# MLA-branch attention: probability transposes moved from TensorE to the planes/send/join DMA path, with a deeper head pipeline and new staging space

A Trainium2 kernel in Tile, reviewed for correctness before it was run.

## The reference

~~~python
import math
import jax, jax.numpy as jnp
from jax import lax
import numpy as np
D_MODEL = 2048
BATCH = 1
SEQ = 256
DEPTH = 1
CHUNK = 64
LEFT_CHUNKS = 8
BAND = (LEFT_CHUNKS + 1) * CHUNK
MEM_LEN = 256
A_HEADS = 16
A_HEAD_DIM = 64
A_WIDTH = A_HEADS * A_HEAD_DIM
MAX_REL = 128
B_HEADS = 16
QK_NOPE = 128
QK_ROPE = 64
V_HEAD = 128
Q_LORA = 512
KV_LORA = 512
ROPE_THETA = 10000.0
B_WIDTH = B_HEADS * V_HEAD
Q_BLOCK = 128
X_HEADS = 4
X_HEAD_DIM = D_MODEL // X_HEADS
D_FF = 5504
N_BRANCH = 2
IN_SPLITS = (A_WIDTH, 2 * A_WIDTH, 3 * A_WIDTH, 3 * A_WIDTH + Q_LORA,
             3 * A_WIDTH + Q_LORA + KV_LORA + QK_ROPE)
IN_COLS = 3 * A_WIDTH + Q_LORA + KV_LORA + QK_ROPE + N_BRANCH * D_MODEL
ALPHA = (2.0 * DEPTH) ** 0.25
BETA = (8.0 * DEPTH) ** -0.25
LN_EPS = 1e-5
RMS_EPS = 1e-6
NEG_INF = -1e30
kernel_name = 'hybrid_chunked_mla_macaron_deepnorm'
def layer_norm(x, g, b):
    xf = x.astype(jnp.float32)
    mu = xf.mean(-1, keepdims=True)
    var = jnp.square(xf - mu).mean(-1, keepdims=True)
    y = (xf - mu) * lax.rsqrt(var + LN_EPS) * g.astype(jnp.float32) + b.astype(jnp.float32)
    return y.astype(x.dtype)
def rms_norm(x, g):
    xf = x.astype(jnp.float32)
    y = xf * lax.rsqrt(jnp.square(xf).mean(-1, keepdims=True) + RMS_EPS) * g.astype(jnp.float32)
    return y.astype(x.dtype)
def swiglu_ffn(x, w_in, w_out):
    g, u = jnp.split(x @ w_in, 2, axis=-1)
    return (jax.nn.silu(g) * u) @ w_out
def rope_tables(seq_len, dim):
    inv = 1.0 / (ROPE_THETA ** (jnp.arange(0, dim, 2, dtype=jnp.float32) / dim))
    ang = jnp.arange(seq_len, dtype=jnp.float32)[:, None] * inv[None, :]
    return jnp.cos(ang)[:, None, :], jnp.sin(ang)[:, None, :]
def apply_rope(x, cos, sin):
    x1, x2 = jnp.split(x.astype(jnp.float32), 2, axis=-1)
    return jnp.concatenate([x1 * cos - x2 * sin, x2 * cos + x1 * sin], axis=-1).astype(x.dtype)
def chunked_relbias_attention(q, k, v, rel_bias):
    b, s, h, d = q.shape
    nc = s // CHUNK
    qc = q.reshape(b, nc, CHUNK, h, d)
    def band(t):
        tc = t.reshape(b, nc, CHUNK, h, d)
        tp = jnp.pad(tc, ((0, 0), (LEFT_CHUNKS, 0), (0, 0), (0, 0), (0, 0)))
        return jnp.concatenate([tp[:, j:j + nc] for j in range(LEFT_CHUNKS + 1)], axis=2)
    kb, vb = band(k), band(v)
    scores = jnp.einsum('bcqhd,bckhd->bchqk', qc, kb).astype(jnp.float32) / math.sqrt(d)
    qi = jnp.arange(CHUNK)[:, None]
    kj = jnp.arange(BAND)[None, :]
    dist = LEFT_CHUNKS * CHUNK + qi - kj
    idx = jnp.clip(dist, -MAX_REL, MAX_REL) + MAX_REL
    bias = rel_bias.astype(jnp.float32)[:, idx]
    key_chunk = jnp.arange(nc)[:, None] - LEFT_CHUNKS + kj // CHUNK
    valid = key_chunk >= 0
    scores = jnp.where(valid[None, :, None, None, :], scores + bias[None, None], NEG_INF)
    p = jax.nn.softmax(scores, axis=-1).astype(v.dtype)
    o = jnp.einsum('bchqk,bckhd->bcqhd', p, vb)
    return o.reshape(b, s, h * d)
def mla_attention(q_lat, kv_lat, q_a_norm, w_q_b, kv_a_norm, w_kv_b, cos, sin):
    b, s, _ = q_lat.shape
    c_q = rms_norm(q_lat, q_a_norm)
    q = (c_q @ w_q_b).reshape(b, s, B_HEADS, QK_NOPE + QK_ROPE)
    q_nope, q_pe = jnp.split(q, [QK_NOPE], axis=-1)
    q = jnp.concatenate([q_nope, apply_rope(q_pe, cos, sin)], axis=-1)
    c_kv, k_pe = jnp.split(kv_lat, [KV_LORA], axis=-1)
    c_kv = rms_norm(c_kv, kv_a_norm)
    kv = (c_kv @ w_kv_b).reshape(b, s, B_HEADS, QK_NOPE + V_HEAD)
    k_nope, v = jnp.split(kv, [QK_NOPE], axis=-1)
    k_pe = apply_rope(k_pe[:, :, None, :], cos, sin)
    k = jnp.concatenate([k_nope, jnp.broadcast_to(k_pe, (b, s, B_HEADS, QK_ROPE))], axis=-1)
    scale = (QK_NOPE + QK_ROPE) ** -0.5
    nb = s // Q_BLOCK
    q_blocks = jnp.moveaxis(q.reshape(b, nb, Q_BLOCK, B_HEADS, QK_NOPE + QK_ROPE), 1, 0)
    key_chunk = jnp.arange(s) // CHUNK
    def block(args):
        qb, start = args
        sc = jnp.einsum('bqhd,bkhd->bhqk', qb, k).astype(jnp.float32) * scale
        q_chunk = (start + jnp.arange(Q_BLOCK)) // CHUNK
        allowed = key_chunk[None, :] <= q_chunk[:, None]
        sc = jnp.where(allowed[None, None], sc, NEG_INF)
        p = jax.nn.softmax(sc, axis=-1).astype(v.dtype)
        return jnp.einsum('bhqk,bkhd->bqhd', p, v)
    starts = jnp.arange(nb, dtype=jnp.int32) * Q_BLOCK
    o = lax.map(block, (q_blocks, starts))
    return jnp.moveaxis(o, 0, 1).reshape(b, s, B_WIDTH)
def hybrid_mixer(u, w_in, gate_bias, rel_bias, q_a_norm, w_q_b, kv_a_norm, w_kv_b,
                 w_o_a, w_o_b, w_out, cos, sin):
    b, s, _ = u.shape
    proj = u @ w_in
    qa, ka, va, q_lat, kv_lat, gates = jnp.split(proj, list(IN_SPLITS), axis=-1)
    shp = (b, s, A_HEADS, A_HEAD_DIM)
    y_a = chunked_relbias_attention(qa.reshape(shp), ka.reshape(shp), va.reshape(shp), rel_bias) @ w_o_a
    y_b = mla_attention(q_lat, kv_lat, q_a_norm, w_q_b, kv_a_norm, w_kv_b, cos, sin) @ w_o_b
    g = jax.nn.sigmoid((gates + gate_bias).astype(jnp.float32)).astype(u.dtype)
    g_a, g_b = jnp.split(g, 2, axis=-1)
    return (g_a * y_a + g_b * y_b) @ w_out
def memory_cross_attention(h, mem, mem_ln_g, mem_ln_b, w_xq, w_xkv, w_xo):
    b, s, _ = h.shape
    m_len = mem.shape[1]
    m = layer_norm(mem, mem_ln_g, mem_ln_b)
    q = (h @ w_xq).reshape(b, s, X_HEADS, X_HEAD_DIM)
    kv = (m @ w_xkv).reshape(b, m_len, 2, X_HEADS, X_HEAD_DIM)
    k, v = kv[:, :, 0], kv[:, :, 1]
    sc = jnp.einsum('bqhd,bkhd->bhqk', q, k).astype(jnp.float32) / math.sqrt(X_HEAD_DIM)
    p = jax.nn.softmax(sc, axis=-1).astype(v.dtype)
    o = jnp.einsum('bhqk,bkhd->bqhd', p, v).reshape(b, s, D_MODEL)
    return o @ w_xo
def setup_inputs(seed: int = 0) -> dict:
    key = jax.random.key(seed)
    ks = iter(jax.random.split(key, 40))
    def nrm(shape, scale):
        return jax.random.normal(next(ks), shape, jnp.float32) * scale
    def gain(shape):
        return 1.0 + nrm(shape, 0.02)
    L, D = DEPTH, D_MODEL
    x = nrm((BATCH, SEQ, D), 1.0)
    mem = nrm((BATCH, MEM_LEN, D), 1.0)
    ffn1_w_in = nrm((L, D, 2 * D_FF), D ** -0.5)
    ffn1_w_out = nrm((L, D_FF, D), BETA * D_FF ** -0.5)
    ln_ffn1_g = gain((L, D))
    ln_ffn1_b = nrm((L, D), 0.02)
    w_in = jnp.concatenate([
        nrm((L, D, 2 * A_WIDTH), D ** -0.5),
        nrm((L, D, A_WIDTH), BETA * D ** -0.5),
        nrm((L, D, Q_LORA + KV_LORA + QK_ROPE), D ** -0.5),
        nrm((L, D, N_BRANCH * D), D ** -0.5),
    ], axis=-1)
    gate_bias = nrm((L, N_BRANCH * D), 0.02)
    rel_bias = nrm((L, A_HEADS, 2 * MAX_REL + 1), 0.3)
    q_a_norm = gain((L, Q_LORA))
    w_q_b = nrm((L, Q_LORA, B_HEADS * (QK_NOPE + QK_ROPE)), Q_LORA ** -0.5)
    kv_a_norm = gain((L, KV_LORA))
    kv_scale = jnp.concatenate([jnp.ones((QK_NOPE,), jnp.float32), jnp.full((V_HEAD,), BETA, jnp.float32)])
    w_kv_b = (nrm((L, KV_LORA, B_HEADS, QK_NOPE + V_HEAD), KV_LORA ** -0.5) * kv_scale
              ).reshape(L, KV_LORA, B_HEADS * (QK_NOPE + V_HEAD))
    w_o_a = nrm((L, A_WIDTH, D), BETA * A_WIDTH ** -0.5)
    w_o_b = nrm((L, B_WIDTH, D), BETA * B_WIDTH ** -0.5)
    w_out = nrm((L, D, D), BETA * D ** -0.5)
    ln_mix_g = gain((L, D))
    ln_mix_b = nrm((L, D), 0.02)
    mem_ln_g = gain((L, D))
    mem_ln_b = nrm((L, D), 0.02)
    w_xq = nrm((L, D, D), D ** -0.5)
    xkv_scale = jnp.array([1.0, BETA], jnp.float32)[:, None, None]
    w_xkv = (nrm((L, D, 2, X_HEADS, X_HEAD_DIM), D ** -0.5) * xkv_scale).reshape(L, D, 2 * D)
    w_xo = nrm((L, D, D), BETA * D ** -0.5)
    ln_x_g = gain((L, D))
    ln_x_b = nrm((L, D), 0.02)
    ffn2_w_in = nrm((L, D, 2 * D_FF), D ** -0.5)
    ffn2_w_out = nrm((L, D_FF, D), BETA * D_FF ** -0.5)
    ln_ffn2_g = gain((L, D))
    ln_ffn2_b = nrm((L, D), 0.02)
    return {'x': x, 'mem': mem,
            'ffn1_w_in': ffn1_w_in, 'ffn1_w_out': ffn1_w_out, 'ln_ffn1_g': ln_ffn1_g, 'ln_ffn1_b': ln_ffn1_b,
            'w_in': w_in, 'gate_bias': gate_bias, 'rel_bias': rel_bias,
            'q_a_norm': q_a_norm, 'w_q_b': w_q_b, 'kv_a_norm': kv_a_norm, 'w_kv_b': w_kv_b,
            'w_o_a': w_o_a, 'w_o_b': w_o_b, 'w_out': w_out, 'ln_mix_g': ln_mix_g, 'ln_mix_b': ln_mix_b,
            'mem_ln_g': mem_ln_g, 'mem_ln_b': mem_ln_b, 'w_xq': w_xq, 'w_xkv': w_xkv, 'w_xo': w_xo,
            'ln_x_g': ln_x_g, 'ln_x_b': ln_x_b,
            'ffn2_w_in': ffn2_w_in, 'ffn2_w_out': ffn2_w_out, 'ln_ffn2_g': ln_ffn2_g, 'ln_ffn2_b': ln_ffn2_b}
def reference(x, mem, ffn1_w_in, ffn1_w_out, ln_ffn1_g, ln_ffn1_b,
              w_in, gate_bias, rel_bias, q_a_norm, w_q_b, kv_a_norm, w_kv_b,
              w_o_a, w_o_b, w_out, ln_mix_g, ln_mix_b,
              mem_ln_g, mem_ln_b, w_xq, w_xkv, w_xo, ln_x_g, ln_x_b,
              ffn2_w_in, ffn2_w_out, ln_ffn2_g, ln_ffn2_b):
    cos, sin = rope_tables(x.shape[1], QK_ROPE)
    h = x
    for l in range(DEPTH):
        h = layer_norm(ALPHA * h + 0.5 * swiglu_ffn(h, ffn1_w_in[l], ffn1_w_out[l]), ln_ffn1_g[l], ln_ffn1_b[l])
        mix = hybrid_mixer(h, w_in[l], gate_bias[l], rel_bias[l], q_a_norm[l], w_q_b[l], kv_a_norm[l],
                           w_kv_b[l], w_o_a[l], w_o_b[l], w_out[l], cos, sin)
        h = layer_norm(ALPHA * h + mix, ln_mix_g[l], ln_mix_b[l])
        xa = memory_cross_attention(h, mem, mem_ln_g[l], mem_ln_b[l], w_xq[l], w_xkv[l], w_xo[l])
        h = layer_norm(ALPHA * h + xa, ln_x_g[l], ln_x_b[l])
        h = layer_norm(ALPHA * h + 0.5 * swiglu_ffn(h, ffn2_w_in[l], ffn2_w_out[l]), ln_ffn2_g[l], ln_ffn2_b[l])
    return h
_drawn_inputs = setup_inputs
def setup_inputs(seed=0):
    import zlib
    import numpy as np
    out = dict(_drawn_inputs(seed))
    spreads = {}
    factors = {'ln_ffn1_g': 2.826,
     'ln_ffn1_b': 2.689,
     'gate_bias': 8.0,
     'rel_bias': 8.0,
     'q_a_norm': 8.0,
     'w_q_b': 4.834,
     'kv_a_norm': 8.0,
     'w_kv_b': 3.293,
     'w_o_a': 3.795,
     'w_o_b': 3.805,
     'w_out': 2.71,
     'ln_mix_g': 2.884,
     'ln_mix_b': 2.84,
     'mem_ln_g': 8.0,
     'mem_ln_b': 30.789,
     'ln_x_g': 2.864,
     'ln_x_b': 2.792,
     'ln_ffn2_g': 7.638,
     'ln_ffn2_b': 7.952}
    for name, (base, spread) in spreads.items():
        noise = np.random.default_rng([zlib.crc32(name.encode()), seed]).standard_normal(out[name].shape)
        drawn = base * np.exp(spread * noise) if base else spread * noise
        out[name] = __import__('jax').numpy.asarray(drawn.astype(out[name].dtype))
    for name, factor in factors.items():
        out[name] = (out[name] * factor).astype(out[name].dtype)
    return out
~~~

## The kernel before

This version passed the check below.

Parts that the change does not touch are left out, as marked.

~~~python
import math
from contextlib import ExitStack, nullcontext
import concourse.bass as bass
import concourse.tile as tile
from concourse import mybir
from concourse.masks import make_identity
from concourse._compat import with_exitstack
F32 = mybir.dt.float32
F32R = mybir.dt.float32r
I32 = mybir.dt.int32
U16 = mybir.dt.uint16
AF = mybir.ActivationFunctionType
ALU = mybir.AluOpType
AX = mybir.AxisListType
PSUM = bass.MemoryType.PSUM
P = 128
S = 256
D = 2048
KT = D // P
D_FF = 5504
NF = D_FF // P
NG = D_FF // 512
F_SPLIT = (24, 19)
SUMS_IN = {2: ("X0", 0), 4: ("X0", 1), 6: None}
AT_FIRST = 4, 6
SUMS_OUT = ({3: ("X1", 0), 5: ("X1", 1), 7: ("X0", 0), 9: ("X0", 1)},
            {3: ("X1", 0), 5: ("X1", 1), 7: ("X0", 0)})
SUMS_YB = {4: ("T0", 0), 6: ("T0", 1), 2: None}
AT_YB = (2, 4, 6), (4, 6)
SUMS_XV = {4: ("H5", 0), 6: ("H5", 1), 2: None}
SUMS_XO = {2: None, 4: ("H2", 0), 6: ("H2", 1)}
AT_XV = (4, 6), (2, 4, 6)
SUM_HOME = ("X2", "X3"),
A_HEADS, A_DIM = 16, 64
B_HEADS, NOPE, ROPE, V_DIM = 16, 128, 64, 128
X_HEADS, X_DIM = 4, 512
LORA = 512
MAX_REL = 128
ALPHA = 2.0 ** 0.25
LN_EPS = 1e-5
RMS_EPS = 1e-6
NEG = -1e30
MAGIC = 0x5F3759DF
UNITS = 2
SOON, NEAR, LATE = 400, 100, -400
WARM = 9
HEADS = ("H4", "H5", "X2", "X3")
PASSES = ((0, 0), (0, 1), (1, 0))
VEC = {}
# ... lines 50 to 57 left out
N_VEC = _n
GB = ["ln_ffn1", "ln_mix", "ln_x", "ln_ffn2"]
# ... lines 60 to 72 left out
class Kernel:
    def __init__(self, ctx, tc, t, out):
        self.tc, self.nc, self.t, self.out = tc, tc.nc, t, out
        def pool(name, bufs=1, **kw):
            return ctx.enter_context(tc.tile_pool(name=name, bufs=bufs, **kw))
# ... lines 78 to 94 left out
    def block(self, tag, shape=(P, 8, S), dt=F32):
        return self.blocks.tile(list(shape), dt, tag=tag, name=self.name(tag))
    def act(self, tags):
        return Act([self.block(g, (P, 4, 2, S), F32R) for g in tags])
    def w2(self, shape=(P, 512), dt=F32):
        return self.work.tile(list(shape), dt, tag="w2", bufs=6, name=self.name("w2"))
    def w1(self, shape=(P, S), dt=F32):
        return self.work.tile(list(shape), dt, tag="w1", bufs=6, name=self.name("w1"))
    def sm(self, tag, n, dt=F32, bufs=None):
        return self.small.tile([P, n], dt, tag=tag, name=self.name(tag), **({"bufs": bufs} if bufs else {}))
    def mm_tile(self):
        return self.ps_mm.tile([P, 512], F32, tag="mm", name=self.name("mm"))
    def at_tile(self):
        return self.ps_at.tile([P, 512], F32, tag="at", name=self.name("at"))
# ... lines 109 to 112 left out
    def prio(self, offset):
        return self.tc.high_priority(offset=offset) if offset else nullcontext()
    def collect(self, build, *args):
        kept, self.items = self.items, []
        build(*args)
        got, self.items = self.items, kept
        return got
    def weave(self, main, side, prio=SOON):
        for i in range(len(main) + 1):
            for f in side.get(i, ()):
# ... lines 123 to 290 left out
    def ln_begin(self, n=4):
        return self.small.tile([P, 5, 6], F32, tag="bn", name=self.name("bn"))[:, :n, :]
# ... lines 293 to 333 left out
    def ln_steps(self, ln, st, x):
# ... lines 335 to 345 left out
        return steps
    def gb_apply(self, i, h, qs=range(4)):
        nc = self.nc
        for q in qs:
# ... lines 350 to 357 left out
    def setup(self):
# ... lines 359 to 362 left out
        self.vecs = self.const.tile([P, N_VEC], F32, name="vecs")
        self.ident = self.const.tile([P, P], F32, name="ident")
        make_identity(nc, self.ident)
        self.mask = self.const.tile([P, 3 * P], F32, name="mask")
        nc.gpsimd.memset(self.mask, 0.0)
        self.mask_out(self.mask)
        self.krope = self.const.tile([P, 2, S], F32, name="krope")
        nc.gpsimd.memset(self.krope, 0.0)
        self.h = [self.res.tile([P, D], F32, tag=f"h{i}", name=f"h{i}") for i in range(2)]
# ... lines 372 to 374 left out
    def start(self):
        nc, t = self.nc, self.t
        xT = self.act(["T0", "T1", "T2", "T3"])
        warm = self.at_tile()
        for _ in range(WARM):
            nc.tensor.matmul(warm[:, :P], self.ones, self.ones, start=True, stop=True)
        ps, qs, fx = self.group_tiles(0), {}, {}
        xr = self.block("H0", (P, KT // 2, S)), self.block("H1", (P, KT // 2, S))
        v = [xr[k // 4][:, k % 4 * 2:k % 4 * 2 + 2, :] for k in range(KT // 2)]
        def x_load(q, k, step=2):
# ... lines 385 to 387 left out
        for k in range(KT // 2):
            raw = self.raw_tile()
            src = t["ffn1_w_in"][0, :, k * 2048:(k + 1) * 2048]
            n = (512, 1024, 2048)[min(k, 2)]
            for c in range(0, 2048, n):
                nc.sync.dma_start(raw[:, c:c + n], src[:, c:c + n])
# ... lines 394 to 403 left out
            if k in AT_FIRST:
                if not qs:
                    qs.update((a, self.group_tile(1)) for a in range(4))
                self.forms_step(fx, SUMS_IN, k, lambda: xT, False)()
                t4 = self.weight_sums(raw, 512, self.block("H5", (P, 2048)))
                w = self.halves(raw[:, 512:], *self.unit()), self.halves(
                    t4, *(self.block(g, (P, 2048), F32R) for g in SUM_HOME[0]))
                self.mm_sums(ps, qs, w, 512, xT, fx[k], 2 * k, k == AT_FIRST[0], k == AT_FIRST[-1])
                continue
# ... lines 413 to 418 left out
    def load_rest(self):
        nc, t = self.nc, self.t
        with self.tc.issue_after(self.last_load.ins):
            for tt in range(2):
                nc.sync.dma_start(self.h[tt], t["x"][tt])
# ... lines 424 to 428 left out
    def raw_tile(self):
        return self.wraw.tile([P, 2048], F32, tag="raw", name=self.name("raw"))
    def unit(self):
        return (self.whi.tile([P, 2048], F32R, tag="hi", name=self.name("hi")),
                self.wlo.tile([P, 2048], F32R, tag="lo", name=self.name("lo")))
    def ffn(self, tag, xT, st, first=None, steps=None, late=None, before=None, tags=None):
# ... lines 435 to 438 left out
        for half, nf in enumerate(F_SPLIT):
# ... lines 440 to 442 left out
            for g in range(-(-nf // 4)):
                j, n = f0 // 4 + g, min(4, nf - 4 * g)
                qs, ps = {}, {}
                if j == 2 and first is not None:
                    self.add(self.load_rest)
                if j == 0 and first is not None:
                    main, (ps, qs, fx) = [], first
                    self.add(lambda qs=qs: self.shared(qs, 512), prio=SOON)
                elif j == 0 and before:
                    main = self.collect(self.first_group, tag, xT, before, ps, fx)
                else:
                    src = t[tag + "_w_in"][j] if n == 4 else t[tag + "_w_in_r"][0]
                    main = self.collect(self.pair_group, bank, src, n * P, KT, xT, SUMS_IN, fx, ps, qs, None, SUM_HOME + ("H5",))
                if turn and n < 4:
                    turn[5] = turn.pop(6)
                self.weave(main, turn or {}, prio=0)
                for c, (home, _) in homes.items():
                    if home == "X1" and c // 2 == g - 1:
# ... lines 461 to 463 left out
                if before and 2 <= j < 6:
                    self.add(lambda q=j - 2: self.gb_apply(2, self.h, (q,)), prio=LATE)
                if j == 0 and first is not None:
                    for c in set(SUMS_IN) - set(AT_FIRST):
# ... lines 468 to 471 left out
            def out(hid=hid):
# ... lines 473 to 478 left out
                else:
                    self.out_pair(bank ^ 1, src[1], 1, nf, x, homes, fh, half == 0, None)
            main = self.collect(out)
            side = dict(turn)
            if end and late:
                side[len(main) - 6] = [late]
            for c, (home, k) in homes.items():
                if home == "X0":
                    side[4 + 2 * k] = side.get(4 + 2 * k, []) + [form(c)]
            if not end:
                for i in range(2):
                    side[len(main) - 3 + i] = [self.forms_step(fx, SUMS_IN, tuple(SUMS_IN)[i], xT)]
            self.weave(main, side, prio=0)
            turn = None
            f0 += nf
# ... lines 494 to 514 left out
    def pair_group(self, bank, src, n, nk, x, at, fx, ps, qs, then=None, sums_in=SUM_HOME):
        steps = -(-nk // 2)
        sums = [c for c in range(steps) if c in at]
        for c in range(steps):
            kts = range(2 * c, min(2 * c + 2, nk))
            ap = src[:, kts[0] * 2 * n:(kts[-1] + 1) * 2 * n]
            if c in at:
# ... lines 522 to 547 left out
    def first_group(self, tag, xT, before, ps, fx):
        t = self.t
        kept = {}
        def part(tt, g, tags=None, held=0, keep=False, again=False):
            def fn(w=None):
                if keep:
                    kept[g] = w
                w = kept.pop(g) if again else w
                if g == 0:
                    ps[tt, 1] = self.group_tile(0)
                self.mm_tok(ps[tt, 1], tt, w, xT(), range(4 * g, 4 * g + 4), g == 0, g == 3)
            ap = t[tag + "_gate"][0, :, g * 2048:(g + 1) * 2048]
            self.add(fn, *(() if again else ((ap, tags),)), held=held)
        first = self.collect(lambda: self.skewed(
            part, (), (None, None, ("X0", "X1", "early"), ("H4", "H5"))))
        self.weave(first, dict(zip((0, 3, 4), before)))
        for g in range(4):
            def fn(w, g=g):
# ... lines 566 to 572 left out
    def hidden(self, ps, j, g, n, hid, qs):
        nc = self.nc
        s, u = {}, {}
        def product():
            for tt in range(2):
# ... lines 578 to 584 left out
                else:
                    s[tt], u[tt] = (self.w2()[:, :n * P] for _ in range(2))
                    nc.scalar.activation(s[tt], ps[tt, 1][:, :n * P], AF.Silu)
                    nc.vector.scalar_tensor_tensor(s[tt], ps[tt, 0][:, :n * P], 0.5, s[tt], ALU.mult, ALU.mult)
                self.planes(s[tt], u[tt], n * P)
        def send():
            for tt in range(2):
                self.send(s[tt], u[tt], n * P)
        def turn():
            hid.blocks += self.act([f"H{g}"]).blocks
            for tt in range(2):
                self.join(s[tt], u[tt], n * P)
                hi, lo = (hid.blk(a, 4 * g, n)[:, :, tt * P:(tt + 1) * P] for a in (0, 1))
                self.split(u[tt].rearrange("p (i q) -> p i q", i=n), hi, lo)
        return product, {2: [send], 6: [turn]}
    def finish(self, tt, n, ps, scale, st):
        nc, h = self.nc, self.h
# ... lines 602 to 610 left out
    def out_proj(self, wname, nk, x, scale, st, steps=None, tags=None, n0=0, other=False, cut=False):
        nc, t, h = self.nc, self.t, self.h
        groups = [list(range(i, min(i + 4, nk))) for i in range(0, nk, 4)]
        def finish(tt, n, ps):
            with self.prio(SOON if n == 3 and st is not None else 0):
                self.finish(tt, n, ps, scale, st)
        kept = {}
        def part(n, tts, i, ps, tags=None, held=0, keep=False, again=False):
            grp = groups[i]
            def fn(w=None):
                if keep:
                    kept[i] = w
                w = kept.pop(i) if again else w
                if cut and again and i == len(groups) - 1:
                    for a in range(2):
                        p = self.mm_tile()
                        self.mm_tok(p[:, :S], 1, w, x(), grp, True, True, a * S, S)
                        hs = h[1][:, n * 512 + a * S:n * 512 + a * S + S]
                        with self.prio(3 * SOON):
                            nc.vector.tensor_tensor(hs, hs, p[:, :S], ALU.add)
                            nc.vector.bn_stats(st[1][:, 3 + a, :], hs)
                    return
                for tt in tts:
# ... lines 634 to 637 left out
                    if short:
                        hs = h[tt][:, n * 512:(n + 1) * 512]
                        with self.prio(3 * SOON):
                            nc.vector.tensor_tensor(hs, hs, ps[tt], ALU.add)
                if i == len(groups) - 1:
# ... lines 643 to 653 left out
    def skewed(self, part, steps, tags=None):
        tags = tags or (None, None, ("X0", "X1"), ("X2", "X3"))
        held = [sum(g is None for g in tags[:j]) for j in range(5)]
        for j in range(4):
            part(0, j, tags=tags[j], held=held[j], keep=True)
        main = self.collect(lambda: [part(1, j, held=held[4] - held[j], again=True) for j in range(4)])
        self.weave(main, dict(zip((0, 3, 4), steps)))
    def softmax(self, s, spans, src=None, scale=1.0):
        nc = self.nc
# ... lines 663 to 672 left out
        for i, (a, b) in enumerate(spans):
            nc.vector.tensor_scalar(s[:, a:b], s[:, a:b], r[:, i:i + 1], None, ALU.mult)
    def behind(self, fn):
        with self.tc.issue_after(self.last_lo.ins):
            fn()
    def words(self, v, n):
        return v.bitcast(U16)[:, :2 * n]
    def planes(self, s, u, n):
        return self.nc.scalar.copy(self.words(u, n).rearrange("p (k c) -> p k c", k=2),
                                   self.words(s, n).rearrange("p (c k) -> p k c", k=2))
    def send(self, s, u, n):
        return self.nc.sync.dma_start_transpose(self.words(s, n).rearrange("p (b q) -> p b q", q=P), self.words(u, n))
    def join(self, s, u, n, behind=None):
        with self.tc.issue_after((behind or self.next_hi).ins):
            self.nc.scalar.copy(self.words(u, n).rearrange("p (c k) -> p k c", k=2),
                                self.words(s, n).rearrange("p (k c) -> p k c", k=2))
# ... lines 689 to 699 left out
    def mixer(self, xT, st, steps):
        nc, t = self.nc, self.t
        SPANS = ((0, P), (P, 3 * P))
        e = self.__dict__
        va, kept, ps1 = {}, {}, {}
        def val(n, tts, g, ps, tags=None, held=0, keep=False, again=False):
            def fn(w=None):
                if keep:
                    kept[g] = w
                w = kept.pop(g) if again else w
                for tt in tts:
                    if g == 0:
                        ps[tt] = self.mm_tile()
                    self.mm_tok(ps[tt], tt, w, xT(), range(4 * g, 4 * g + 4), g == 0, g == 3)
                if g == 3:
                    if "t" not in va:
                        va["t"] = self.block("H4", (P, 2, 1024))
                    for tt in tts:
                        (nc.vector.tensor_copy if tt else nc.scalar.copy)(
# ... lines 719 to 721 left out
        ps = {}
        first = self.collect(lambda: self.skewed(
            lambda tt, g, **kw: val(0, (tt,), g, ps, **kw), (),
            (None, None, ("H5", "H0", "early"), ("X0", "X1", "turned"))))
        a, b, c = steps(1)
        self.weave(first, {0: a, 3: b, 4: c})
        gates, fx = {}, {}
        second = self.collect(lambda: [val(1, (0, 1), g, ps1) for g in range(4)])
        self.weave(second, {1 + i: [self.forms_step(fx, SUMS_IN, c, xT)] for i, c in enumerate(SUMS_IN)}, prio=0)
        bias = {}
        def load_bias(n):
            if "t" not in bias:
                bias["t"] = self.block("X1", (P, 2, 1024))
            nc.gpsimd.dma_start(bias["t"][:, n % 2, :], t["gate_row"][n:n + 1, :].to_broadcast([P, 1024]))
        def gate(n):
            ps, qs = {}, {}
            def product():
                g = gates[n] = self.block(f"H{n}", (P, 2, 2, 512))
                for tt in range(2):
                    for a in range(2):
# ... lines 742 to 753 left out
        def lat_scale():
            self.lat = self.block("H5", (P, 2, 2, 512))
            v, y, a = (self.sm(n, 4, bufs=1) for n in ("lv", "ly", "la"))
            for tt in range(2):
# ... lines 758 to 770 left out
        def lat_turn(k, b):
            def fn():
# ... lines 773 to 775 left out
                for i in range(2):
# ... lines 777 to 781 left out
                    hi, lo = (self.c.at(half, 4 * k + j) for half in (0, 1))
                    with self.prio(SOON):
                        nc.scalar.mul(hi, p, gain)
                        nc.vector.scalar_tensor_tensor(lo, p, gain, hi.bitcast(F32), ALU.mult, ALU.subtract)
# ... lines 786 to 791 left out
        def kpe(w):
            both = w[0].rearrange("p (k m) -> p k m", k=KT)
            with self.prio(SOON):
                nc.scalar.copy(both[:, :, 64:], w[1].rearrange("p (k m) -> p k m", k=KT)[:, :, 64:].bitcast(F32))
            rope = self.rotation()
# ... lines 797 to 831 left out
        CAUSAL = ((0, 0, P), (P, 1, S))
        rel = {}
        def load_rel(i):
            if i == 0:
                rel["t"] = self.block("X3", (P, 2, 2, 3 * P))
            if i < A_HEADS // 2:
                b = rel["t"][:, i % 2]
# ... lines 839 to 841 left out
        def a_scores(i):
            def fn():
                load_rel(i + 1)
                for j in range(2):
# ... lines 846 to 848 left out
                    s = self.w2()
                    with self.prio(NEAR):
                        nc.vector.scalar_tensor_tensor(s[:, :3 * P], ps[:, :3 * P], 1.0 / math.sqrt(A_DIM), bias,
                                                       ALU.mult, ALU.add)
                        self.softmax(s, SPANS)
                    sc[i, j] = s
                for j in range(2 if i + 1 < NA else 0):
                    pt[i, j] = self.w2()
                    self.planes(sc[i, j], pt[i, j], 3 * P)
            self.add(fn)
        def a_send(i):
            def fn():
                for j in range(2):
                    with self.tc.issue_after(self.last_load.ins):
                        self.sent = self.send(sc[i, j], pt[i, j], 3 * P)
            return fn
        def a_join(i):
            return lambda: [self.join(sc.pop((i, j)), pt[i, j], 3 * P) for j in range(2)]
        def a_trans(i):
            def fn():
                for j in range(2):
                    pt[i, j] = self.transpose_p(sc.pop((i, j)), (0, P, 2 * P))
            return fn
        def pv(ps, v, pT):
            nc.tensor.matmul(ps[:, :S], v(0), pT[:, :S], start=True, stop=False)
            nc.tensor.matmul(ps[:, P:S], v(1), pT[:, S:S + P], start=False, stop=True)
        def a_out(i):
            def fn():
                if i == 0:
                    oA["t"] = self.act(["H5", "X2"])
                ps = self.at_tile()
                for j in range(2):
                    c = (2 * i + j) * A_DIM
                    pv(ps[64 * j:64 * j + 64], lambda kt: va["t"][:, kt, c:c + A_DIM], pt.pop((i, j)))
                self.split(ps[:, :S], oA["t"].at(0, i), oA["t"].at(1, i))
            return fn
        rope_items = []
        def rope_part(g):
            return (v[:, 4 * g:4 * g + 4, :] for v in (self.rt, self.sw))
        def rope_turn(rot, ks, g):
            for v, k in zip(rope_part(g), range(2)):
                if k in ks:
                    nc.vector.tensor_tensor(v, v, rot[:, k:k + 1, :].to_broadcast([P, 4, S]), ALU.mult)
        def rope_add(g):
            r, sw = rope_part(g)
            nc.vector.tensor_tensor(r, r, sw, ALU.add)
        for g in range(2):
            def fn(w, g=g):
                if g == 0:
                    self.rt = self.block("T0")
                    self.rot = self.rotation()
                for j in range(4):
                    ps = self.mm_tile()
                    self.mm_wide(ps, w, self.c, range(4), j * 512)
                    self.total(ps, self.rt[:, 4 * g + j, :])
            rope_items.append((fn, (t["w_qr"][g],), 0, 0))
        def rope_first():
            self.sw = self.block("T1")
            r, sw = rope_part(0)
            swap(sw, r)
            rope_turn(self.rot, (0, 1), 0)
            rope_add(0)
        rope_items.insert(1, (rope_first, (), 0, 0))
        def rope_table():
            r, sw = rope_part(1)
            swap(sw, r, nc.gpsimd)
            nc.gpsimd.dma_start(self.sw[:, :2, :], t["rope"])
        rope_late = {1: rope_table, 3: lambda: rope_turn(self.sw[:, :2, :], (0,), 1),
                     4: lambda: rope_turn(self.sw[:, :2, :], (1,), 1), 6: lambda: rope_add(1)}
        self.add(lambda: load_rel(0))
        a_proj(0)
        NA = A_HEADS // 2
        bq, bsc, bpt, bv, oB, kept = {}, {}, {}, {}, {}, {}
        def b_proj(h):
            def vfn(w, g=h // 4):
                if g == 0:
                    bv["t"] = self.block("X3", (P, 2, 2, 512))
                for tt in range(2):
                    ps = self.mm_tile()
                    self.mm_tok(ps, tt, w, self.c, range(4, 8), True, True)
                    (nc.scalar.copy if tt else nc.vector.tensor_copy)(bv["t"][:, g % 2, tt, :], ps)
            if h % 4 == 0:
                self.add(vfn, t["w_v"][h // 4])
            def fn(w=None):
                if h % 2 == 0:
                    kept[h + 1] = w
                else:
                    w = kept.pop(h)
                for k in range(2):
                    ps = self.mm_tile()
                    c = h % 2 * 1024 + k * 512
                    self.mm_wide(ps, w, self.c, range(4 * k, 4 * k + 4), c)
                    bq[h, k] = self.total(ps)
            self.add(fn, *(() if h % 2 else (t["w_nope"][h // 2],)), held=h % 2)
        def b_scores(h, held):
            def fn():
                ps = scores([(bq.pop((h, 0)), bq.pop((h, 1))),
                             (self.rt[:, h // 2, :], self.krope[:, h % 2, :])], CAUSAL)
                s = self.w2()
                with self.prio(NEAR):
                    nc.vector.scalar_tensor_tensor(s[:, :3 * P], ps[:, :3 * P], float((NOPE + ROPE) ** -0.5),
                                                   self.mask, ALU.mult, ALU.add)
                    self.softmax(s, SPANS)
                bsc[h] = s
            self.add(fn, held=held)
        def b_trans(h, held):
            def fn():
                bpt[h] = self.transpose_p(bsc.pop(h), (0, P, 2 * P))
            self.add(fn, held=held)
        def b_out(h, held):
            def fn():
                if h == 0:
                    oB["t"] = Act([])
                if h % 4 == 0:
                    oB["t"].blocks += self.act([("T2", "T3", "H4", "T1")[h // 4]]).blocks
                ps = self.at_tile()
                pv(ps, lambda kt: bv["t"][:, h // 4 % 2, kt, h % 4 * P:h % 4 * P + P], bpt.pop(h))
                self.split(ps[:, :S], oB["t"].at(0, h), oB["t"].at(1, h))
            self.add(fn, held=held)
        for i in range(NA):
            side = [lat_turn(i, 0)] if i < 2 else [], [lat_turn(i, 1)] if i < 2 else []
            if i > 1:
                side[0].extend(f(i - 2) for f in (a_send, a_join, a_out))
            if i + 1 < NA:
                a_proj(i + 1, side)
            else:
                self.items += rope_items[:2]
                for f in side[0]:
                    self.add(f)
                self.items += rope_items[2:]
            a_scores(i)
        b_proj(0)
        for f in (a_send, a_join, a_out):
            self.add(f(NA - 2), held=1)
        b_proj(1)
        for h in range(B_HEADS + 1):
            held = int(h % 2 and h + 2 < B_HEADS)
            if h < B_HEADS:
                b_scores(h, held)
            if h == 0:
                self.add(a_trans(NA - 1))
            if h == B_HEADS:
                ends = [i[0] for i in self.collect(lambda: (b_trans(h - 1, held), b_out(h - 1, 0)))]
                break
            if h > 0:
                b_trans(h - 1, held)
            if h + 2 < B_HEADS:
                b_proj(h + 2)
            if h > 0:
                b_out(h - 1, int(h % 2 == 0 and h + 2 < B_HEADS))
            else:
                self.add(a_out(NA - 1), held=1)
            if h in rope_late:
                self.add(lambda f=rope_late[h]: self.behind(f), held=int(h % 2 == 0))
            if h in (2, 5, 8, 11):
                self.add(lambda q=h // 3: self.gb_apply(0, self.h, (q,)), held=int(h % 2 == 0), prio=LATE)
        mix, fb = Act([]), {}
        def out_a(g):
            ps = {}
            def done():
                for n in range(2):
                    for tt in range(2):
                        v = gates[2 * g + n][:, tt, 0, :]
                        nc.vector.tensor_tensor(v, v, ps[tt, n], ALU.mult)
            self.pair_group(g, t["w_o_a"][g], 512, 8, lambda: oA["t"], (), None, ps, {})
            self.add(done)
        def out_b(g):
            ps, qs = {}, {}
            def done():
                for n in range(2):
                    v = gates[2 * g + n]
                    for tt in range(2):
                        s = qs["add"][tt, n]
                        nc.vector.tensor_tensor(s, s, ps[tt, n], ALU.add)
                        nc.vector.tensor_tensor(v[:, tt, 1, :], v[:, tt, 1, :], s, ALU.mult)
                    nc.vector.tensor_tensor(v[:, :, 1, :], v[:, :, 1, :], v[:, :, 0, :], ALU.add)
                    if g == 0 or n:
                        for tt in range(2):
                            self.planes(v[:, tt, 1, :], v[:, tt, 0, :], 512)
            def send(n):
                def fn():
                    for tt in range(2):
                        v = gates[2 * g + n][:, tt]
                        with self.tc.issue_after(self.last_load.ins):
                            self.sent = self.send(v[:, 1, :], v[:, 0, :], 512)
                return fn
            def turn(n, sent=True):
                def fn():
                    mix.blocks += self.act([("X0", "X1", "T0", "X3")[2 * g + n]]).blocks
                    for tt in range(2):
                        v = gates[2 * g + n][:, tt]
                        if sent:
                            self.join(v[:, 1, :], v[:, 0, :], 512)
                            p = v[:, 0, :]
                        else:
                            p = self.group_tile(g)
                            for j in range(4):
                                nc.tensor.transpose(p[:, j * P:(j + 1) * P], v[:, 1, j * P:(j + 1) * P], self.ident)
                        hi, lo = (mix.blk(a, 8 * g + 4 * n, 4)[:, :, tt * P:(tt + 1) * P] for a in (0, 1))
                        self.split(p.rearrange("p (j q) -> p j q", j=4), hi, lo)
                return fn
            self.pair_group(g, t["w_o_b"][g], 512, KT, lambda: oB["t"], AT_YB[g], fb, ps, qs, None,
                            (("H5", "X2"), "X3"))
            self.add(done, prio=SOON)
            if g:
                return {2: [turn(0, False)], 3: [send(1)], 5: [turn(1)]}
            return {2: [send(0)], 4: [send(1)], 5: [turn(0)], 6: [turn(1)]}
        main = self.collect(lambda: out_a(0))
        self.weave(main, {1: ends}, prio=0)
        out_a(1)
        for c in (2, 4, 6):
            self.add(self.forms_step(fb, SUMS_YB, c, lambda: oB["t"]))
        side = out_b(0)
        last = {}
        main = self.collect(lambda: last.update(out_b(1)))
        self.weave(main, side, prio=0)
        def out():
            for g in range(2):
                self.out_pair(g, t["w_out"][g], g, KT, lambda: mix, (), None, True, st)
        side = self.mem_norm()
        for i, fs in last.items():
            side.setdefault(i, []).extend(fs)
        self.weave(self.collect(out), side, prio=0)
    def mem_norm(self):
        nc, t = self.nc, self.t
        e = self.mem = {}
        def load():
            e["m"] = [self.block(f"T{1 + tt}", (P, D)) for tt in range(2)]
            e["raw"] = [self.block(g) for g in ("T3", "H4")]
            for j in range(2):
                nc.gpsimd.dma_start(e["m"][j], t["mem"][j])
            for j in range(2):
                nc.gpsimd.dma_start(e["raw"][j], t["memT"][:, 8 * j:8 * j + 8, :])
        def stat():
            e["diag"] = self.w2((P, 4, P))
            e["ones"] = self.w1((P, P))
            nc.gpsimd.memset(e["ones"], 1.0)
            for tt in range(2):
                st = self.ln_begin()
                with self.tc.issue_after(self.last_lo.ins):
                    for n in range(4):
                        self.ln_piece(st, e["m"][tt], n)
                kept = self.chain
                mean, r, _ = self.ln_scale(st)
                self.chain = kept
                for k, v in enumerate((mean, r)):
                    nc.vector.tensor_scalar(e["diag"][:, 2 * k + tt, :], self.ident, v, None, ALU.mult)
            e["mT"] = self.act(["H0", "H1", "H2", "H3"])
        def spread():
            ps = self.at_tile()
            for j in range(4):
                nc.tensor.matmul(ps[:, j * P:(j + 1) * P], e["ones"], e["diag"][:, j, :], start=True, stop=True)
            e["mr"] = self.w2((P, 2, 1, S))
            nc.scalar.copy(e["mr"].rearrange("p a o s -> p (a o s)"), ps)
# ... lines 1103 to 1114 left out
    def mem_kv(self, st, steps):
# ... lines 1116 to 1127 left out
        def val(g):
            ps, qs = {}, {}
            def done():
                if g == 0:
                    e["v"] = [self.block(f"X{tt}", (P, D)) for tt in range(2)]
                for (tt, a), s in qs["add"].items():
                    c = (2 * g + a) * 512
# ... lines 1135 to 1145 left out
        form = lambda c: self.forms_step(fx, SUMS_XV, c, x)
        self.weave(self.collect(all_items), {
            0: a[0] + b[0], 2: a[1], 4: a[2], 5: [form(4)], 6: b[1], 7: [form(6)], 8: b[2], 10: [form(2)]}, prio=0)
        self.add(lambda: self.gb_apply(1, self.h))
    def cross(self, xT, st, steps):
        nc, t, e = self.nc, self.t, self.mem
# ... lines 1152 to 1165 left out
        def scores(h):
            def fn():
# ... lines 1168 to 1173 left out
                s = self.w2()
                with self.prio(NEAR):
                    self.softmax(s, ((0, S), (S, 2 * S)), src=ps,
                                 scale=float(1.0 / math.sqrt(X_DIM)))
                sc[h] = s
                if h + 2 < X_HEADS:
                    pt[h] = self.w2()
                    self.planes(s, pt[h], 512)
                if h == 0:
                    values(0)
            self.add(fn)
        def values(h):
            v[h] = self.block(f"H{2 + h % 2}", (P, 2, 2, X_DIM), F32R)
            for kt in range(2):
                self.split(e["v"][kt][:, h * X_DIM:(h + 1) * X_DIM], v[h][:, 0, kt, :], v[h][:, 1, kt, :])
        def turn(h):
            def join():
                s, u = sc.pop(h), pt[h]
                self.join(s, u, 512)
                pt[h] = [self.w2(dt=F32R) for _ in range(2)]
                self.split(u.rearrange("p (t k c) -> p k t c", t=2, k=2),
                           *(v.rearrange("p (k t c) -> p k t c", t=2, k=2) for v in pt[h]))
            def send():
                with self.tc.issue_after(self.last_load.ins):
                    self.sent = self.send(sc[h], pt[h], 512)
            return {0: send, 1: lambda: values(h + 1), 2: join}
        def trans(h):
            self.add(lambda: pt.__setitem__(h, self.transpose_p(sc.pop(h), (0, S, P, S + P), True)))
        def out(h):
            def fn():
# ... lines 1204 to 1216 left out
        for h in range(X_HEADS):
# ... lines 1218 to 1223 left out
            if h > 0:
                out(h - 1)
        last = self.collect(lambda: [f(X_HEADS - 1) for f in (trans, out)])
        last = [i[0] for i in last]
        def all_items():
            self.out_pair(0, t["w_xo"][0], 0, KT, x, SUMS_XO, fx, True, st, (("X0", "X1"), "T3"))
            self.out_proj("w_xo_r", KT, x, True, st, steps, (
                ("T0", "T1", "early"), ("T2", "T3", "early"), ("H0", "H1", "early"), ("H2", "H3", "early")), 2, True)
        self.weave(self.collect(all_items), {1: [form(2)], 2: last + [form(4)], 4: [form(6)]}, prio=0)
    def final_steps(self, st):
        nc, t, h = self.nc, self.t, self.h
        e = {}
        def load():
            e["gb"] = [self.block(f"T{j}", (P, D)) for j in range(2)]
            with self.tc.issue_after(self.last_load.ins):
                for j in range(2):
                    nc.sync.dma_start(e["gb"][j], t["gb"][3, j:j + 1, :].to_broadcast([P, D]))
# ... lines 1241 to 1259 left out
    def build(self):
# ... lines 1261 to 1266 left out
        self.ffn("ffn1", xT, st, ps0, ln[0], tags=(
            ("T0", "T1", "early"), ("T2", "T3", "early"), ("X0", "X1", "early"), ("X2", "X3", "early")))
        self.mixer(xT, st, ln[0])
        self.mem_kv(st, ln[1])
# ... lines 1271 to 1298 left out
def _layout(i):
# ... lines 1300 to 1329 left out
    r["gate_row"] = a["gate_bias"][0].reshape(2, 4, 512).transpose(1, 0, 2).reshape(4, 1024)
    wq = a["w_q_b"][0].reshape(LORA, B_HEADS, NOPE + ROPE)
    wkv = a["w_kv_b"][0].reshape(LORA, B_HEADS, NOPE + V_DIM)
    nope = lambda m: _feat(m.reshape(LORA, -1))
    both = np.concatenate([nope(wq[:, :, :NOPE]), nope(wkv[:, :, :NOPE])], 2)
# ... lines 1335 to 1355 left out
    r["rope"] = np.stack([np.tile(cos, (4, 1)), np.tile(np.concatenate([-sin, sin], 0), (2, 1))], 1).astype(np.float32)
    return {k: np.ascontiguousarray(v) for k, v in r.items()}
def kernel(**inputs):
# ... lines 1359 to 1363 left out
    t = {
        k: nc.dram_tensor(k, v.shape, mybir.dt.from_np(v.dtype), kind="ExternalInput").ap()
        for k, v in arrays.items()
    }
    out = nc.dram_tensor("out", (1, S, D), F32, kind="ExternalOutput").ap()
    with tile.TileContext(nc) as tc:
        kernel_body(tc, t, out)
    r = run_bass_kernel_spmd(nc, [arrays], core_ids=[0])
    return r.results[0]["out"]
~~~

## The change

The sixteen MLA heads stop transposing their softmax matrices on TensorE. They use the path that the chunked branch already has: split the fp32 words into two 16-bit planes, transpose them with a DMA from the sync queue, and join them again on ScalarE. The pipeline deepens so that a head is joined and multiplied by V three trips after its scores, which hides the DMA latency. Staging uses space that is free at that point: H4 for heads 0 to 7, T1 for heads 8 to 11, and the spent rows of the rotated-query block for heads 12 to 15. The last heads drain inside the first output-projection group.

~~~diff
--- before.py
+++ after.py
@@ -917,9 +917,9 @@
                      4: lambda: rope_turn(self.sw[:, :2, :], (1,), 1), 6: lambda: rope_add(1)}
         self.add(lambda: load_rel(0))
         a_proj(0)
         NA = A_HEADS // 2
-        bq, bsc, bpt, bv, oB, kept = {}, {}, {}, {}, {}, {}
+        bq, bsc, bpt, bpl, bu, bv, oB, kept = {}, {}, {}, {}, {}, {}, {}, {}
         def b_proj(h):
             def vfn(w, g=h // 4):
                 if g == 0:
                     bv["t"] = self.block("X3", (P, 2, 2, 512))
@@ -950,22 +950,33 @@
                                                    self.mask, ALU.mult, ALU.add)
                     self.softmax(s, SPANS)
                 bsc[h] = s
             self.add(fn, held=held)
-        def b_trans(h, held):
+        def b_planes(h):
             def fn():
-                bpt[h] = self.transpose_p(bsc.pop(h), (0, P, 2 * P))
-            self.add(fn, held=held)
-        def b_out(h, held):
+                if h in (0, 8):
+                    bu["t"] = self.block(("H4", "T1")[h // 8], (P, 4, 512))
+                u = self.rt.rearrange("p (a b) s -> p a (b s)", b=2)[:, h % 3, :] if h > 11 else bu["t"][:, h % 4, :]
+                bpl[h] = self.planes(bsc[h], u, 3 * P)
+                bpt[h] = u
+            return fn
+        def b_send(h):
+            def fn():
+                with self.tc.issue_after(self.last_load.ins):
+                    self.sent = self.send(bsc[h], bpt[h], 3 * P)
+            return fn
+        def b_join(h):
+            return lambda: self.join(bsc.pop(h), bpt[h], 3 * P, bpl[min(h + 2, B_HEADS - 1)])
+        def b_out(h):
             def fn():
                 if h == 0:
                     oB["t"] = Act([])
                 if h % 4 == 0:
                     oB["t"].blocks += self.act([("T2", "T3", "H4", "T1")[h // 4]]).blocks
                 ps = self.at_tile()
                 pv(ps, lambda kt: bv["t"][:, h // 4 % 2, kt, h % 4 * P:h % 4 * P + P], bpt.pop(h))
                 self.split(ps[:, :S], oB["t"].at(0, h), oB["t"].at(1, h))
-            self.add(fn, held=held)
+            return fn
         for i in range(NA):
             side = [lat_turn(i, 0)] if i < 2 else [], [lat_turn(i, 1)] if i < 2 else []
             if i > 1:
                 side[0].extend(f(i - 2) for f in (a_send, a_join, a_out))
@@ -980,29 +991,31 @@
         b_proj(0)
         for f in (a_send, a_join, a_out):
             self.add(f(NA - 2), held=1)
         b_proj(1)
-        for h in range(B_HEADS + 1):
+        for h in range(B_HEADS):
             held = int(h % 2 and h + 2 < B_HEADS)
-            if h < B_HEADS:
-                b_scores(h, held)
-            if h == 0:
-                self.add(a_trans(NA - 1))
-            if h == B_HEADS:
-                ends = [i[0] for i in self.collect(lambda: (b_trans(h - 1, held), b_out(h - 1, 0)))]
-                break
+            b_scores(h, held)
+            self.add(b_planes(h), held=held) if h else self.add(a_trans(NA - 1))
             if h > 0:
-                b_trans(h - 1, held)
+                self.add(b_send(h - 1), held=held)
+            if h > 2:
+                self.add(b_join(h - 3), held=held)
             if h + 2 < B_HEADS:
                 b_proj(h + 2)
-            if h > 0:
-                b_out(h - 1, int(h % 2 == 0 and h + 2 < B_HEADS))
-            else:
+            held = int(h % 2 == 0 and h + 2 < B_HEADS)
+            if h == 0:
                 self.add(a_out(NA - 1), held=1)
+                self.add(b_planes(0), held=1)
+            if h > 2 and h + 1 < B_HEADS:
+                self.add(b_out(h - 3), held=held)
             if h in rope_late:
-                self.add(lambda f=rope_late[h]: self.behind(f), held=int(h % 2 == 0))
+                self.add(lambda f=rope_late[h]: self.behind(f), held=held)
             if h in (2, 5, 8, 11):
-                self.add(lambda q=h // 3: self.gb_apply(0, self.h, (q,)), held=int(h % 2 == 0), prio=LATE)
+                self.add(lambda q=h // 3: self.gb_apply(0, self.h, (q,)), held=held, prio=LATE)
+        n = B_HEADS - 1
+        ends = {1: [b_out(n - 3), b_send(n), b_join(n - 2), b_out(n - 2)],
+                2: [b_join(n - 1), b_out(n - 1)], 3: [b_join(n), b_out(n)]}
         mix, fb = Act([]), {}
         def out_a(g):
             ps = {}
             def done():
@@ -1053,9 +1066,9 @@
             if g:
                 return {2: [turn(0, False)], 3: [send(1)], 5: [turn(1)]}
             return {2: [send(0)], 4: [send(1)], 5: [turn(0)], 6: [turn(1)]}
         main = self.collect(lambda: out_a(0))
-        self.weave(main, {1: ends}, prio=0)
+        self.weave(main, ends, prio=0)
         out_a(1)
         for c in (2, 4, 6):
             self.add(self.forms_step(fb, SUMS_YB, c, lambda: oB["t"]))
         side = out_b(0)
~~~

## The check

The check is the build for the chip, then a run in the instruction-level simulator with its race detector on. The run must end, and the outputs must be finite and agree with the reference within bounds. The ways it can end:

A. it passes
B. a data race: two accesses to the same memory (SBUF, PSUM or DRAM) that nothing orders, a PSUM bank conflict among them
C. a semaphore race: a wait that different increments can meet, or an increment or clear that is not ordered with a wait and can change what the wait sees
D. deadlock or hang: instructions wait on each other for ever, whether the build finds the cycle, the simulator stops, or the run times out
E. NaN or inf turns up in an output or on the way
F. wrong values: finite, but they differ from the reference by more than the check allows
G. a read of memory that was never written or still holds another tile's data, or an access out of bounds
H. the build refuses the kernel: no space, an operand or instruction that the hardware rules do not allow, or a check of the builder such as low-precision accumulation
I. the chip stops the program with an error

## The review, before the run

**Life of one staging slot.** `u = bpt[h]` is used four times. `b_planes(h)` writes it, `b_send(h)` reads it into `bsc[h]`, `b_join(h)` writes the transposed fp32 words back into it, and `b_out(h)` reads it in `pv`. The slot is therefore busy from planes(h) until out(h).

The code order in trip h is scores(h), planes(h), send(h-1), join(h-3), proj(h+2), out(h-3). When planes(h) is issued, heads h-3, h-2 and h-1 are all still in flight. Four slots are needed.

**Heads 0 to 11.** `bu["t"][:, h % 4, :]` gives four slots. planes(4) in trip 4 reuses the slot of head 0, whose join and out were in trip 3. This is safe, and the same holds up to head 11.

**Heads 12 to 15.** The view is `self.rt.rearrange("p (a b) s -> p a (b s)", b=2)[:, h % 3, :]`. Heads 12, 13 and 14 get pairs 0, 1 and 2, and head 15 gets pair 0 again. Scores 12 to 15 read `rt` rows 6 and 7 (`self.rt[:, h // 2, :]`), so pairs 0 to 2 hide no live query. The reuse by head 15 is different:

- Trip 15 issues planes(15), which writes pair 0, then send(14), then join(12), which writes all 768 words of pair 0.
- The drain then runs `b_out(n - 3), b_send(n), ...`, that is out(12) and then send(15).
- send(15) therefore transposes the joined matrix of head 12 as if it were the planes of head 15.

Tile keeps these accesses in exactly this order, so there is no race. The planes of head 15 are simply lost. `bpl[min(h + 2, B_HEADS - 1)]` only places join(12) behind planes(14) and does not change the order.

Head 12 itself survives: send(12) read pair 0 in trip 13, and join(12) takes its data from `bsc[12]`.

**What head 15 then holds.** The joined words are interleaved low/high. `send` and `join` treat words 384 to 767 as the high plane. On even partitions, the high half of a rebuilt fp32 value is thus the low half of a probability in columns 192 to 383.

The input factors make MLA scores very wide: q elements have std about 39 and k about 26, so scaled scores have std about 830. Most rows are exactly one-hot with zero low words. Roughly a quarter have a second key within the range of exp, which gives about 25 to 30 arbitrary low words in that region.

As high words these carry arbitrary exponents. About a quarter exceed 2^64, and each has one chance in 256 of being NaN or inf. Values that large pass `w_o_b` and `w_out` into the layer norm, where the variance overflows. A non-finite row is more likely than a merely wrong one.

**Checked and found safe**
- H4: `va` is last read in a_out(7), issued before planes(0). The H4 block of `oB` is first written in out(8), after out(7).
- T1: `self.sw` ends with rope_add(1) in trip 6 and planes(8) is in trip 8. out(12) takes T1 after out(11).
- T0: the YB sums take it after out(15), which sits at index 3 of the first out_a group.
- w2: four `s` tiles are live at a time against six slots, and the tiles of `transpose_p` are gone for all but a_trans(7).
- Shapes: 3P fp32 is 768 words, six 128-word blocks. The joined order matches `pv` (`pT[:, :S]`, then `pT[:, S:S + P]`).
- 16-bit copies: ScalarE computes in fp32, so uint16 values stay exact.
- Transposes: every send is on `nc.sync`, so there is one transposing stream. The Trainium skill's "DMA: Bandwidth & Descriptors" warns about two streams in flight.
- Ordering edges: join(h) follows planes(h+2), which is traced earlier, so no cycle forms.
- Drain: `ends` uses indices 1 to 3, inside the four steps of out_a(0).

**Least trusted place:** the `h % 3` slot choice together with planes(15) being issued ahead of join(12).

Chances: A 4%, B 2%, C 1%, D 4%, E 55%, F 29%, G 2%, H 2%, I 1%.

Forecast: E.

## The result

The version produced NaN or inf.

~~~text
NonfiniteError: T0_1240_8146 has 1 nan elements, 0.0030517578125%
~~~

## The repair

A later version passed the same check. Against the failing version:

~~~diff
--- before.py
+++ after.py
@@ -914,26 +914,26 @@
             swap(sw, r, nc.gpsimd)
             nc.gpsimd.dma_start(self.sw[:, :2, :], t["rope"])
         rope_late = {1: rope_table, 3: lambda: rope_turn(self.sw[:, :2, :], (0,), 1),
                      4: lambda: rope_turn(self.sw[:, :2, :], (1,), 1), 6: lambda: rope_add(1)}
         self.add(lambda: load_rel(0))
         a_proj(0)
         NA = A_HEADS // 2
         bq, bsc, bpt, bpl, bu, bv, oB, kept = {}, {}, {}, {}, {}, {}, {}, {}
         def b_proj(h):
-            def vfn(w, g=h // 4):
+            def vfn(w, g=(h - 2) // 4 if h else 0):
                 if g == 0:
                     bv["t"] = self.block("X3", (P, 2, 2, 512))
                 for tt in range(2):
                     ps = self.mm_tile()
                     self.mm_tok(ps, tt, w, self.c, range(4, 8), True, True)
                     (nc.scalar.copy if tt else nc.vector.tensor_copy)(bv["t"][:, g % 2, tt, :], ps)
-            if h % 4 == 0:
+            if h == 0 or h % 4 == 2 and h > 2:
                 self.add(vfn, t["w_v"][h // 4])
             def fn(w=None):
                 if h % 2 == 0:
                     kept[h + 1] = w
                 else:
                     w = kept.pop(h)
                 for k in range(2):
                     ps = self.mm_tile()
                     c = h % 2 * 1024 + k * 512
@@ -949,19 +949,19 @@
                     nc.vector.scalar_tensor_tensor(s[:, :3 * P], ps[:, :3 * P], float((NOPE + ROPE) ** -0.5),
                                                    self.mask, ALU.mult, ALU.add)
                     self.softmax(s, SPANS)
                 bsc[h] = s
             self.add(fn, held=held)
         def b_planes(h):
             def fn():
                 if h in (0, 8):
                     bu["t"] = self.block(("H4", "T1")[h // 8], (P, 4, 512))
-                u = self.rt.rearrange("p (a b) s -> p a (b s)", b=2)[:, h % 3, :] if h > 11 else bu["t"][:, h % 4, :]
+                u = self.rt.rearrange("p (a b) s -> p a (b s)", b=2)[:, h % 4, :] if h > 11 else bu["t"][:, h % 4, :]
                 bpl[h] = self.planes(bsc[h], u, 3 * P)
                 bpt[h] = u
             return fn
         def b_send(h):
             def fn():
                 with self.tc.issue_after(self.last_load.ins):
                     self.sent = self.send(bsc[h], bpt[h], 3 * P)
             return fn
         def b_join(h):
~~~

## Which parts matter

Each of these was run through the same check:

- only the part of the repair at lines 923 to 923 (from `def vfn(w, g=h // 4):`) of the failing version: produced NaN or inf, as before
- only the part of the repair at lines 930 to 930 (from `if h % 4 == 0:`) of the failing version: produced NaN or inf, as before
- only the part of the repair at lines 958 to 958 (from `u = self.rt.rearrange("p (a b) s -> p a (b s)", b=2)[:, h % 3, :] if h`) of the failing version: gave wrong values ("output 0 (1, 256, 2048): relative error 8.058e-01 (under 2e-2 is asked for); farthest at (0, 180, 1268): -19.45062255859375 for 12.531420707702637")
- the repair without its part at lines 923 to 923 (from `def vfn(w, g=h // 4):`) of the failing version: passed the check
- the repair without its part at lines 930 to 930 (from `if h % 4 == 0:`) of the failing version: gave wrong values ("output 0 (1, 256, 2048): relative error 1.402e+00 (under 2e-2 is asked for); farthest at (0, 174, 21): 28.35468101501465 for -26.02300262451172")
- the repair without its part at lines 958 to 958 (from `u = self.rt.rearrange("p (a b) s -> p a (b s)", b=2)[:, h % 3, :] if h`) of the failing version: produced NaN or inf, as before

## Why

Two independent faults are in the change. The tool met the first, and the second would have failed the check by itself.

**The staging slot of head 15.** Heads 12 to 15 stage in `self.rt`, tag `T0`, at `[:, h % 3, :]`. Since 12 % 3 = 15 % 3 = 0, heads 12 and 15 share pair 0. In code order:
1. Trip 15: planes(15) writes pair 0.
2. Trip 15: send(14).
3. Trip 15: join(12) writes the same 768 half-words of pair 0.
4. Drain index 1: out(12) reads pair 0, and then send(15) reads it.

`bpl[min(h + 2, B_HEADS - 1)]` puts join(12) behind planes(14) only. Tile keeps these accesses in order, so nothing races. The planes of head 15 are lost, and send(15) transposes head 12's joined words instead. These alternate low and high halves, while the later join takes half-words 384 to 767 as the high plane. On even partitions, low mantissa bits therefore become sign and exponent. One such word with an all-ones exponent and a nonzero mantissa is NaN.

The message fits. One element at 0.0030517578125% means 32768 elements, or 128 × 256. That is the shape of `pT[:, :S]`, the first float read of the joined words in `pv`, since `join` writes through a U16 view. A single NaN also points to a place before any matmul, which would spread it. The score matmuls read `self.rt[:, h // 2, :]` only 128 × 128 at a time, and heads 12 to 15 read rows 6 and 7, which pairs 0 to 2 never touch.

**The V tile.** `bv["t"]` has two slots, chosen by `g % 2`. In trip h, `b_proj(h + 2)` comes before `b_out(h - 3)`. In trip 6, b_proj(8) writes group 2 into slot 0, and then out(3) reads slot 0 expecting group 0. In trip 10, b_proj(12) writes group 3 into slot 1 before out(7) reads group 1. Heads 3 and 7 use V of the wrong group. The old code ran out(h-1), so out(3) came in trip 4, well before the overwrite.

**What the repair does.**
- Line 958, `h % 4`, gives heads 12 to 15 four separate pairs. Pair 3 covers rows 6 and 7, last read by scores(13) and scores(15), and planes(15) follows scores(15). This is a cure. Alone it removes the NaN and leaves relative error 8.058e-01, the V fault. The repair without it still gives NaN.
- Line 930, `h == 0 or h % 4 == 2 and h > 2`, moves the V loads to b_proj(6), (10) and (14), in trips 4, 8 and 12. Slot 0 is now overwritten after out(3) in trip 6, and slot 1 after out(7) in trip 10. Each group still arrives before its first reader: out(4) in trip 7, out(8) in trip 11, out(12) in the drain. This is also a cure. Alone it still gives NaN, because the staging clash remains.
- Line 923 cures nothing. For h = 0, 6, 10 and 14, `h // 4` and `(h - 2) // 4 if h else 0` give the same 0, 1, 2 and 3, and the repair without it passes. Without line 930 it even does harm: b_proj(4), (8) and (12) are labelled groups 0, 1 and 2 while holding weights 1, 2 and 3. That fits the 1.402e+00.

The necessary pair is lines 958 and 930, which is the run that passed without 923.

**Not settled.** The message does not name the instruction; the `pv` read is inferred from the size and the order. No run shows per-head errors, so heads 3, 7 and 15 come from counting.

## On a chip

Yes: both overwrites happen in program order, so a chip would compute the same wrong operands, with head 15 built from scrambled words and heads 3 and 7 using another group's V. Whether NaN or only wrong numbers come out depends on the data. This rests on the code; nothing shown was run on a chip.

## The review in hindsight

The forecast was right, and so was the cause of the first failure. The step that decided it was following pair 0 through trip 15 and the drain: planes(15), then join(12), then out(12), then send(15). It then asked which half-words would become exponents, and that turned "wrong" into "non-finite".

The real flaw is a second fault that was missed. The review wrote out the trip order "scores(h), planes(h), send(h-1), join(h-3), proj(h+2), out(h-3)" and counted slots for the staging buffers and the `w2` tiles. The V tile `bv["t"]`, which `b_out` also reads, is not in the review at all.

The same count there would have shown the clash: two slots by `g % 2`, a new group written by b_proj(8) in trip 6, and out(3) after it in the same trip. Repairing the slot index alone, as the review's finding suggests, would have left an error of 8.058e-01.

## What to carry to other kernels

When a consumer is moved to a later trip, recount the slots of every buffer it reads, including those the change leaves untouched. Here the new staging space was one slot short, and a slot of the old two-slot V tile was overwritten one step before the last reader of the group it held. Write out the code order within the trip where a slot is reused, and continue it into the drain. After finding one fault, finish the count: curing the NaN alone exposed wrong values that had been there all along.
